# A change to a kernel

A Trainium2 kernel in raw Bass. Each change is traced through the code before it is run; then its result is given, and at the end why.

## The inputs

From the reference program:

~~~python
D_MODEL = 1024
BATCH = 1
SEQ = 256
DEPTH = 2
A_HEADS = 8
A_HEAD_DIM = 64
A_LATENT = 128
IDX_HEADS = 8
IDX_DIM = 32
TOPK_MAX = 256
Q_BLOCK = 128
R_HEADS = 4
R_DK = 128
R_DV = 128
R_CHUNK = 128
CONV_WIDTH = 31
P_HEADS = 8
P_NKEYS = 128
P_EXPERTS = P_NKEYS * P_NKEYS
P_QDIM = 256
P_TOPK = 16
P_TOKEN_BLOCK = 128
EPS = 1e-6
IN_SIZES = (A_HEADS * A_HEAD_DIM,
            A_LATENT,
            IDX_HEADS * IDX_DIM,
            IDX_DIM,
            IDX_HEADS,
            R_HEADS * R_DK,
            R_HEADS * R_DK,
            R_HEADS * R_DV,
            R_HEADS * R_DV)
W_IN_COLS = sum(IN_SIZES)
MIX_WIDTH = A_HEADS * A_HEAD_DIM + R_HEADS * R_DV
kernel_name = 'hybrid_dsa_retention_conformer_peer'
_drawn_inputs = setup_inputs
def setup_inputs(seed: int = 0) -> dict:
    key = jax.random.key(seed)
    ks = iter(jax.random.split(key, 32))
    n_even = (DEPTH + 1) // 2
    n_odd = DEPTH // 2
    D = D_MODEL
    def nrm(shape, scale):
        return jax.random.normal(next(ks), shape, jnp.float32) * scale
    def gain(shape):
        return 1.0 + nrm(shape, 0.01)
    return {
        'x': nrm((BATCH, SEQ, D), 1.0),
        'mix_norm_e': gain((n_even, D)),
        'w_in': nrm((n_even, D, W_IN_COLS), D ** -0.5),
        'kv_norm': gain((n_even, A_LATENT)),
        'w_uk': nrm((n_even, A_HEADS, A_LATENT, A_HEAD_DIM), A_HEAD_DIM ** -0.5),
        'w_uv': nrm((n_even, A_HEADS, A_LATENT, A_HEAD_DIM), A_LATENT ** -0.5),
        'w_o': nrm((n_even, MIX_WIDTH, D), MIX_WIDTH ** -0.5),
        'mix_norm_o': gain((n_odd, D)),
        'conv_w1': nrm((n_odd, D, 2 * D), D ** -0.5),
        'conv_b1': nrm((n_odd, 2 * D), 0.01),
        'conv_dw': nrm((n_odd, CONV_WIDTH, D), CONV_WIDTH ** -0.5),
        'conv_dw_b': nrm((n_odd, D), 0.01),
        'conv_ln_g': gain((n_odd, D)),
        'conv_ln_b': nrm((n_odd, D), 0.01),
        'conv_w2': nrm((n_odd, D, D), D ** -0.5),
        'conv_b2': nrm((n_odd, D), 0.01),
        'ffn_norm': gain((DEPTH, D)),
        'peer_wq': nrm((DEPTH, D, P_HEADS * P_QDIM), D ** -0.5),
        'peer_keys': nrm((DEPTH, 2, P_NKEYS, P_QDIM // 2), (P_QDIM // 2) ** -0.5),
        'peer_u': nrm((DEPTH, P_EXPERTS, D), D ** -0.5),
        'peer_v': nrm((DEPTH, P_EXPERTS, D), D ** -0.5),
        'final_norm': gain((D,)),
    }
def setup_inputs(seed=0):
    import zlib
    import numpy as np
    out = dict(_drawn_inputs(seed))
    spreads = {}
    factors = {'kv_norm': 8.0,
     'mix_norm_o': 8.0,
     'conv_b1': 8.0,
     'conv_dw_b': 5.412,
     'conv_ln_g': 8.0,
     'conv_ln_b': 8.0,
     'conv_b2': 7.175,
     'ffn_norm': 8.0,
     'peer_wq': 3.087,
     'peer_keys': 3.084,
     'peer_u': 3.387,
     'peer_v': 3.053,
     'final_norm': 5.512}
    for name, (base, spread) in spreads.items():
        noise = np.random.default_rng([zlib.crc32(name.encode()), seed]).standard_normal(out[name].shape)
        drawn = base * np.exp(spread * noise) if base else spread * noise
        out[name] = __import__('jax').numpy.asarray(drawn.astype(out[name].dtype))
    for name, factor in factors.items():
        out[name] = (out[name] * factor).astype(out[name].dtype)
    return out
~~~

## The kernel

This version passes the check below. Parts that the changes do not touch are left out, as marked.

~~~python
import concourse.bass as bass
from concourse import mybir
from contextlib import ExitStack
import numpy as np
P = 128
D = 1024
KD = D // P
TILES = 2
SEQ = TILES * P
LAYERS = 2
A_HEADS, A_DIM, LATENT = 8, 64, 128
I_HEADS, I_DIM = 8, 32
TOPK = SEQ // 4
R_HEADS, R_D = 4, 128
# ... lines 15 to 19 left out
C_QA = 0
C_CKV = C_QA + A_HEADS * A_DIM
C_QI = C_CKV + LATENT
C_KI = C_QI + I_HEADS * I_DIM
C_WI = C_KI + I_DIM
C_RQ = C_WI + I_HEADS
C_RK = C_RQ + R_HEADS * R_D
C_RV = C_RK + R_HEADS * R_D
C_RG = C_RV + R_HEADS * R_D
C_END = C_RG + R_HEADS * R_D
W_PARTS = [(C_CKV, C_RQ), (C_QA, C_CKV), (C_RQ, C_RK), (C_RK, C_RV), (C_RV, C_RG), (C_RG, C_END)]
RING = 16
AHEAD = 5
BATCH = 4
# ... lines 34 to 40 stand in the diff
LOWEST = -3e38
NORMS = [(0, 0), (0, 1), (1, 0), (1, 1), (2, 0), (3, 0), (2, 1), (3, 1), (4, 0), (4, 1)]
# ... lines 43 to 49 left out
CP_DW, CP_BA, CP_BG, CP_DWB, CP_G, CP_B = 0, KD * TAPS, KD * TAPS + KD, KD * TAPS + 2 * KD, KD * TAPS + 3 * KD, KD * TAPS + 4 * KD
CP = CP_B + KD
def hybrid_decoder_trunk_kernel(nc, x, gains, w_in, kv_norm, uk_t, uv_w, w_o, rot, decay,
# ... lines 53 to 63 left out
    with ctx:
        def sb(name, shape, dt=f32):
            return ctx.enter_context(nc.sbuf_tensor(name, shape, dt))
        def sem(name):
            return ctx.enter_context(nc.semaphore(name))
        ring = sb("ring", [P, RING, 2 * D])
        x_tok = sb("x_tok", [P, TILES, D])
        h_tok = sb("h_tok", [P, TILES, D])
        h_t = sb("h_t", [P, KD, P])
# ... lines 73 to 109 left out
        ring_flat = ring[:, :, :].rearrange("p r c -> p (r c)")
        at = [0]
        def in_ring(*dims):
            n = int(np.prod(dims))
            v = ring_flat[:, at[0]:at[0] + n]
            at[0] += n
            names = "abcd"[:len(dims)]
            sizes = {names[i]: dims[i] for i in range(len(dims) - 1)}
            return v if len(dims) == 1 else v.rearrange(f"p ({' '.join(names)}) -> p {' '.join(names)}", **sizes)
        w_part = [in_ring(KD, b - a) for a, b in W_PARTS]
        w_end = at[0]
        at[0] = 0
# ... lines 122 to 142 stand in the diff
        rg = in_ring(TILES, R_HEADS * R_D)
        ukt_sb = in_ring(4, LATENT)
        uvw_sb = in_ring(A_HEADS * A_DIM)
        c_tok = in_ring(TILES, LATENT)
        c_t = in_ring(SEQ)
        wi = in_ring(TILES, I_HEADS)
        rot_sb = in_ring(2, SEQ)
# ... lines 150 to 156 stand in the diff
        kvg = in_diag[:, 2 * SEQ:2 * SEQ + LATENT]
        ckv_raw = in_diag[:, 3 * SEQ:3 * SEQ + TILES * LATENT].rearrange("p (t c) -> p t c", t=TILES)
# ... lines 159 to 170 left out
        side = ctx.enter_context(nc.psum_tensor("side", [P, 4, 512], f32))
        side_flat = side[:, :, :].rearrange("p b c -> p (b c)")
# ... lines 173 to 176 left out
        pm = ctx.enter_context(nc.psum_tensor("pm", [P, 4 * 512], f32))
        x_loaded = [sem(f"x_loaded{t}") for t in range(TILES)]
        w_in_loaded = [sem(f"w_in_loaded{i}") for i in range(len(W_PARTS))]
        rot_loaded, uk_loaded, small_loaded, decay_loaded = sem("rot_loaded"), sem("uk_loaded"), sem("small_loaded"), sem("decay_loaded")
        const_ready = sem("const_ready")
        gain_loaded = [sem(f"gain_loaded{i}") for i in range(2)]
        norm_root, h_ready, h_t_ps, h_t_ready = sem("norm_root"), sem("h_ready"), sem("h_t_ps"), sem("h_t_ready")
        x_ready = sem("x_ready")
        bias_added = sem("bias_added")
        proj_ps = sem("proj_ps")
        proj_read = [sem(f"proj_read{b}") for b in range(4)]
        ckv_root, c_ready, c_t_ps, c_t_ready = sem("ckv_root"), sem("c_ready"), sem("c_t_ps"), sem("c_t_ready")
# ... lines 189 to 194 stand in the diff
        ql_ps, ql_ready = sem("ql_ps"), sem("ql_ready")
        logit_ps, logit_ready, expo_ready, prob_ready = sem("logit_ps"), sem("logit_ready"), sem("attn_exp"), sem("prob_ready")
        p_t_ps, p_t_ready, o_ps, o_ready, a_ps, a_ready = (sem(n) for n in ("p_t_ps", "p_t_ready", "o_ps", "o_ready", "a_ps", "a_ready"))
        wo_ps, wo_read = sem("wo_ps"), sem("wo_read")
        w_loaded = [sem(f"w_loaded{i}") for i in range(WBUF)]
        q_ps, q_t_ready, s_ps, s_read, topk_on = sem("q_ps"), sem("q_t_ready"), sem("s_ps"), sem("s_read"), sem("topk_on")
        lead_ready, gate_exp, picks_ready = sem("lead_ready"), sem("gate_exp"), sem("picks_ready")
        gathered = [sem(f"gathered{r}") for r in range(RING)]
        idx_copied, may_gather = sem("idx_copied"), sem("may_gather")
        dots_ready, act_ready, diag_ready, v_added, v_multiplied = (sem(n) for n in ("dots_ready", "act_ready", "diag_ready", "v_added", "v_multiplied"))
        acc_closed = sem("acc_closed")
        pw_ps, sig_ready, glu_ready = sem("pw_ps"), sem("sig_ready"), sem("glu_ready")
        conv_steps, mu_ps, yc_ready, ysq_ready, var_ps, root_ready, u_ready, zsig_ready, z_ready = (
            sem(n) for n in ("conv_steps", "mu_ps", "yc_ready", "ysq_ready", "var_ps", "root_ready", "u_ready", "zsig_ready", "z_ready"))
# ... lines 209 to 222 stand in the diff
        def head_slot(h):
            return (h % 2) * 2 + h // 2
        PROJ = [("ckv", 0, 0), ("ckv", 1, 0), ("qi", 0, 0), ("ki", 0, 0), ("qi", 1, 0), ("ki", 1, 0), ("qa", 0, 1), ("c_t", 0, 0),
                ("rq", 0, 2), ("rk", 0, 3), ("rv", 0, 4), ("rg", 0, 5),
                ("qa", 1, 1), ("rq", 1, 2), ("rk", 1, 3), ("rv", 1, 4), ("rg", 1, 5)]
        def job_of(kind, i=0):
            return next(n for n, (k, j, _) in enumerate(PROJ) if (k, j) == (kind, i))
        @block.sync
        def _(sp):
            for t in range(TILES):
                sp.dma_start(x_tok[:, t, :], x[t * P:(t + 1) * P, :]).then_inc(x_loaded[t], 16)
            sp.dma_start(gain[:, 0, :], gains[0:1, :].broadcast_to([P, D])).then_inc(gain_loaded[0], 16)
            sp.dma_start(gain[:, 1, :], gains[0:1, :].broadcast_to([P, D])).then_inc(gain_loaded[1], 16)
            for i, (a, b) in enumerate(W_PARTS):
                sp.dma_start(w_part[i], w_in_v[:, :, a:b]).then_inc(w_in_loaded[i], 16)
                if i == 0:
                    sp.dma_start(kvg, kv_norm.broadcast_to([P, LATENT])).then_inc(uk_loaded, 16)
                    sp.dma_start(ukt_sb, uk_t).then_inc(uk_loaded, 16)
                    sp.dma_start(uvw_sb, uv_w).then_inc(uk_loaded, 16)
                    sp.dma_start(rot_sb, rot).then_inc(rot_loaded, 16)
                    sp.dma_start(decay_sb[0], decay[:, :, 0:P]).then_inc(decay_loaded, 16)
            sp.dma_start(keys_sb[:, :, :, :], keys_t).then_inc(small_loaded, 16)
            sp.dma_start(chan_sb[:, :], chan).then_inc(small_loaded, 16)
            def load_gain(kind, e):
                g = GAIN_LOADS.index((kind, e))
                user, of = GAIN_LOADS[g - 2]
                sp.wait_ge(h_ready if user == "norm" else bias_added, of + 1)
                row = gains[NORMS[e][0]:NORMS[e][0] + 1, :] if kind == "norm" else b2
                sp.dma_start(gain[:, g % 2, :], row.broadcast_to([P, D])).then_inc(gain_loaded[g % 2], 16)
            def multiplied(n):
# ... lines 253 to 260 left out
                for t, first in enumerate(W_CONV):
                    if first <= n < first + KD:
                        return pw_ps, t * KD + n - first + 1
                    if first + KD <= n < first + KD + 4:
                        return w2_ps, t * 4 + n - first - KD + 1
            def load_chunks(view, first, end, start=0):
                for c in range(start, end):
                    n = first + c
                    if n >= WBUF:
                        sp.wait_ge(*multiplied(n - WBUF))
                    else:
                        sp.wait_ge(ret_s_ready, 1)
                    sp.dma_start(wbuf[:, n % WBUF, :, :], view[:, :, c * WCOLS:(c + 1) * WCOLS]) \
                      .then_inc(w_loaded[n % WBUF], 16)
            load_gain("norm", 2)
            load_gain("norm", 3)
            load_chunks(w_o_v, W_O[0], 2)
            sp.wait_ge(proj_ps, job_of("qa", 1) + 1)
            sp.dma_start(decay_sb[1], decay).then_inc(decay_loaded, 16)
            load_chunks(w_o_v, W_O[0], 4, 2)
            load_chunks(wq_v[0], W_PHASE[0], 6)
            load_chunks(w_o_v, W_O[1], 4)
            load_chunks(wq_v[0], W_PHASE[0] + 4, P_HEADS, 6)
# ... lines 284 to 286 left out
            load_chunks(w1_v, W_CONV[0], KD)
            load_gain("norm", 5)
            load_chunks(w2_v, W_CONV[0] + KD, 4)
# ... lines 290 to 300 left out
            for t in range(TILES):
                sp.wait_ge(h_ready, FIN + t + 1)
                sp.dma_start(out[t * P:(t + 1) * P, :], h_tok[:, t, :]).then_inc(stored, 16)
            sp.wait_ge(stored, 16 * TILES)
        @block.gpsimd
        def _(pool):
            pool.memset(ident[:, :], 1.0)
            pool.memset(zeros[:, :], 0.0)
            pool.memset(mean_w[:, :], 1.0 / D)
            pool.memset(eps[:, :], EPS)
            pool.iota(iota16[:, :], [[1, P_TOP]], base=0, channel_multiplier=0,
                      allow_small_or_imprecise_dtypes=True).then_inc(const_ready, 1)
# ... lines 313 to 318 stand in the diff
                    pool.wait_ge(ready, t + 1)
                    pool.affine_select(out=src[:, t, 0:s], in_=src[:, t, 0:s], compare_op=ALU.is_ge, fill=fill,
                                       base=P * t, pattern=[[-1, s]], channel_multiplier=1).then_inc(done, 1)
            def gathers(p):
                layer, t = p // 2, p % 2
                rounds = PICKS // RING
                with pool.Fori(0, rounds // 2) as i:
                    for half in range(2):
# ... lines 327 to 333 left out
                        for r in range(RING):
                            freed = r0 * RING + r + 1
# ... lines 336 to 342 stand in the diff
                                pool.wait_ge(gathered[r - AHEAD + RING], i * 32 + 16 * r0)
                            pool.sem_inc(may_gather, 1)
# ... lines 345 to 350 stand in the diff
        def _(act):
            def norm(e):
# ... lines 353 to 357 left out
                act.activation(h_tok[:, t, :], x_tok[:, t, :], ACT.Square, accum_out=ss[:, e:e + 1])
                act.drain()
                act.activation(root[:, e:e + 1], ss[:, e:e + 1], ACT.Sqrt, bias=eps[:, :], scale=1.0 / D).then_inc(norm_root, 1)
            def keep_h_t(e, dst):
                act.wait_ge(h_t_ps, e + 1)
                act.copy(dst, norm_at(e).rearrange("p (k c) -> p k c", k=KD)).then_inc(h_t_ready, 1)
# ... lines 364 to 368 left out
            def read(kind, t):
                n = job_of(kind, t)
                act.wait_ge(proj_ps, n + 1)
# ... lines 372 to 374 left out
            def keep_latents(t):
                ps, done = read("ckv", t)
                act.copy(ckv_raw[:, t, :], ps[:, 0:LATENT])
                act.mul(wi[:, t, :].rearrange("p (a b) -> p a b", a=4),
                        ps[:, LATENT:LATENT + I_HEADS].rearrange("p (b a) -> p a b", a=4), I_HEADS ** -0.5).then_inc(done, 1)
# ... lines 380 to 382 left out
                act.activation(c_root[:, t:t + 1], c_ss[:, t:t + 1], ACT.Sqrt, bias=eps[:, :], scale=1.0 / LATENT).then_inc(ckv_root, 1)
            def keep_index(t):
                ps, done = read("qi", t)
                act.copy(qi_t[:, :, columns(t)], ps[:, 0:2 * P].rearrange("p (k c) -> p k c", k=2)).then_inc(done, 1)
                ps, done = read("ki", t)
                act.copy(ki_t[:, columns(t)], ps[:, 0:P]).then_inc(done, 1)
            def relu_index(t):
                s = P * (t + 1)
                act.wait_ge(idx_ps, t + 1)
                act.activation(rel[t].rearrange("p (a c) -> p a c", a=4), side[:, :, 0:2 * s], ACT.Relu).then_inc(rel_ready, 1)
            def keep_qa(t):
                ps, done = read("qa", t)
                act.copy(qa_t[:, :, columns(t)], ps[:, :].rearrange("p (k c) -> p k c", k=4)).then_inc(done, 1)
            def keep_rv(t):
                ps, done = read("rv", t)
                act.copy(rv[:, t, :], ps[:, :]).then_inc(done, 1)
            def gate_of_retention(t):
                n = job_of("rg", t)
                act.wait_ge(proj_ps, n + 1)
                act.activation(rg[:, t, :], pm[:, (n % 4) * 512:(n % 4) * 512 + 512], ACT.Sigmoid).then_inc(rg_sig, 1)
            def root_of_group_norm(t):
                g = slice(t * R_HEADS, (t + 1) * R_HEADS)
                act.wait_ge(gn_var, t + 1)
                act.activation(gn_root[:, g], gn_mv[:, g, 1:2].rearrange("p g s -> p (g s)"), ACT.Sqrt, bias=eps[:, :]).then_inc(gn_rooted, 1)
            def keep_retained(t):
                act.wait_ge(b_t_ps, t + 1)
                act.copy(mix_t[t][:, 4:8, :], b_t_at[t].rearrange("p (k c) -> p k c", k=4)).then_inc(b_t_ready, 1)
            def keep_absorbed(t):
                act.wait_ge(ql_ps, t + 1)
                act.copy(ql_t[t].rearrange("p (b c) -> p b c", b=2), absorbed_ps[t]).then_inc(ql_ready, 1)
            def exp_logits(t):
                act.wait_ge(logit_ready, t + 1)
                act.activation(logit[t], logit[t], ACT.Exp).then_inc(expo_ready, 1)
# ... lines 416 to 424 stand in the diff
            keep_latents(1)
# ... lines 426 to 428 left out
            keep_qa(0)
# ... lines 430 to 449 stand in the diff
                u = p * P_HEADS + b
# ... lines 451 to 481 left out
            def gate_of_glu(t, n):
                c = n % 4
                act.wait_ge(pw_ps, t * KD + n + 1)
                act.wait_ge(glu_ready, t * KD + n + 1)
                act.activation(gate_sig[:, c, :], pm[:, c * 512 + P:c * 512 + 2 * P], ACT.Sigmoid,
                               bias=chan_sb[:, CP_BG + n:CP_BG + n + 1]).then_inc(sig_ready, 1)
            def conv_norm(t):
# ... lines 489 to 491 left out
                act.activation(rstd_y[:, :], pm[:, P:2 * P], ACT.Sqrt, bias=eps[:, :]).then_inc(root_ready, 1)
                act.wait_ge(u_ready, t + 1)
# ... lines 494 to 504 stand in the diff
            expert_round(0, 0)
# ... lines 506 to 540 left out
        def _(dve):
# ... lines 542 to 562 left out
            def rotary(t, j):
                n = job_of(("rq", "rk")[j], t)
                dve.wait_ge(proj_ps, n + 1)
                dve.wait_ge(rot_loaded, 16)
                ps = pm[:, (n % 4) * 512:(n % 4) * 512 + 512].rearrange("p (i a c) -> p i a c", i=2, a=2)
                tok = slice(t * P, (t + 1) * P)
                cos, sin = (rot_sb[:, w, tok].unsqueeze(1).broadcast_to([P, 2, P]) for w in range(2))
                for a in range(2):
                    dve.tensor_tensor(rot_cos[:, a, :, :], ps[:, :, a, :], cos, ALU.mult)
                    last = dve.tensor_tensor(rot_sin[:, a, :, :], ps[:, :, 1 - a, :], sin, ALU.mult)
                last.then_inc(proj_read[n % 4], 1)
                dve.drain()
                dve.tensor_tensor(rqk[:, j, :, 0, tok], rot_cos[:, 0, :, :], rot_sin[:, 0, :, :], ALU.subtract)
                dve.tensor_tensor(rqk[:, j, :, 1, tok], rot_cos[:, 1, :, :], rot_sin[:, 1, :, :], ALU.add).then_inc(rot_ready, 1)
                dve.drain()
            def swish_of_retention(t):
                n = job_of("rg", t)
                dve.wait_ge(rg_sig, t + 1)
                dve.tensor_tensor(rg[:, t, :], pm[:, (n % 4) * 512:(n % 4) * 512 + 512], rg[:, t, :], ALU.mult) \
                    .then_inc(proj_read[n % 4], 1)
# ... lines 583 to 590 left out
            def take_top(t):
                s = P * (t + 1)
                dve.wait_ge(causal_ready, t + 1)
                for _ in range(TOPK // 8):
                    dve.max(best8, score[:, t, 0:s])
                    dve.drain()
                    dve.match_replace(score[:, t, 0:s], best8, score[:, t, 0:s], TAKEN)
                    dve.drain()
                dve.tensor_scalar(mask[:, t, 0:s], score[:, t, 0:s], TAKEN, OFF, ALU.not_equal, ALU.mult).then_inc(taken_ready, 1)
            def decay_scores(t):
                dve.wait_ge(ret_s_ps, t + 1)
                dve.wait_ge(decay_loaded, 16 * (t + 1))
                w = P * (t + 1)
                dve.tensor_tensor(s_t[t].rearrange("p (b h) c -> p b h c", b=2),
                                  retention_ps[t][:, :, 0:2 * w].rearrange("p b (h c) -> p b h c", h=2),
                                  decay_sb[t].rearrange("p (b h) c -> p b h c", b=2), ALU.mult).then_inc(ret_s_ready, 1)
            def group_norm(t):
                ps = retained_ps[t]
                of_tile = slice(t * R_HEADS, (t + 1) * R_HEADS)
                dve.wait_ge(ret_ps, t + 1)
                for h in range(R_HEADS):
                    dve.bn_stats(gn_stat[:, t * R_HEADS + h, :], ps[:, h * R_D:(h + 1) * R_D])
                dve.drain()
                for h in range(R_HEADS):
                    last = dve.bn_aggr(gn_mv[:, t * R_HEADS + h, :], gn_stat[:, t * R_HEADS + h, :])
                last.then_inc(gn_var, 1)
                dve.wait_ge(gn_rooted, t + 1)
                dve.reciprocal(gn_rstd[:, of_tile], gn_root[:, of_tile])
                dve.drain()
                for h in range(R_HEADS):
                    g = t * R_HEADS + h
                    dve.tensor_scalar(b_tok[t][:, h * R_D:(h + 1) * R_D], ps[:, h * R_D:(h + 1) * R_D],
                                      gn_mv[:, g, 0:1], gn_rstd[:, g:g + 1], ALU.subtract, ALU.mult)
                dve.drain()
                dve.tensor_tensor(b_tok[t], b_tok[t], rg[:, t, :], ALU.mult).then_inc(b_ready, 1)
            def logits(t):
                s = P * (t + 1)
                lg = logit[t].rearrange("p (h s) -> p h s", h=A_HEADS)
                dve.wait_ge(logit_ps, t + 1)
                dve.wait_ge(mask_ready, t + 1)
                dve.scalar_tensor_tensor(out=lg, in0=logits_at[t].rearrange("p (h s) -> p h s", h=A_HEADS),
                                         scalar=A_DIM ** -0.5, in1=mask[:, t, 0:s].unsqueeze(1).broadcast_to([P, A_HEADS, s]),
                                         op0=ALU.mult, op1=ALU.add)
                dve.drain()
                dve.tensor_reduce(row_max, lg, AX.X, ALU.max)
                dve.drain()
                dve.tensor_tensor(lg, lg, row_max.unsqueeze(2).broadcast_to([P, A_HEADS, s]), ALU.subtract).then_inc(logit_ready, 1)
            def probs(t):
                s = P * (t + 1)
                lg = logit[t].rearrange("p (h s) -> p h s", h=A_HEADS)
                dve.wait_ge(expo_ready, t + 1)
                dve.tensor_reduce(row_sum, lg, AX.X, ALU.add)
                dve.drain()
                dve.reciprocal(row_inv, row_sum)
                dve.drain()
                dve.tensor_tensor(lg, lg, row_inv.unsqueeze(2).broadcast_to([P, A_HEADS, s]), ALU.mult).then_inc(prob_ready, 1)
                dve.drain()
# ... lines 648 to 652 left out
                    dve.drain().then_inc(x_ready, 1)
            index_scores(0)
# ... lines 655 to 673 stand in the diff
                t, pair = p % 2, range(2)
                both = [(b, j) for b in pair for j in range(2)]
                side = {(b, j): ps_s[:, b, j * P:(j + 1) * P] for b, j in both}
                flat = [cand[:, b, :, :].rearrange("p a b -> p (a b)") for b in pair]
                for b in pair:
                    dve.wait_ge(s_ps, i * 2 + (p * P_HEADS + b + 1))
                    dve.sem_inc(topk_on, 1)
                    for j in range(2):
                        dve.max(top_v[:, b, j, 0:8], side[b, j])
# ... lines 683 to 759 left out
            def close_sum(p):
                dve.wait_ge(acc_closed, p + 1)
                dve.tensor_copy(x_tok[:, p % 2, HALF:D], acc).then_inc(x_ready, 1)
# ... lines 763 to 769 left out
            def conv_quad(t, q):
                tiles = range(4 * q, 4 * q + 4)
                for c in tiles:
                    dve.wait_ge(sig_ready, t * KD + c + 1)
# ... lines 774 to 776 left out
                for w in range(TAPS):
                    for c in tiles:
                        src, dst = glu[:, c, w:w + P], y_t[:, c, :]
                        tap = chan_sb[:, CP_DW + c * TAPS + w:CP_DW + c * TAPS + w + 1]
                        if w == 0:
                            dve.wait_ge(glu_ready, 4 + t * KD + c + 1)
# ... lines 783 to 802 left out
            def conv_out(t):
# ... lines 804 to 807 left out
                for c in range(4):
                    n = 4 * t + c
                    dve.wait_ge(w2_ps, n + 1)
                    xs = x_tok[:, t, c * WCOLS:(c + 1) * WCOLS]
                    dve.tensor_tensor(xs, xs, pm[:, c * 512:c * 512 + WCOLS], ALU.add)
# ... lines 813 to 821 stand in the diff
                add_projected(1, c)
            heads(0, 2)
# ... lines 824 to 857 left out
        def _(pe):
# ... lines 859 to 864 left out
            def product(dst, lhs, rhs):
                for k in range(KD):
                    last = pe.matmul(dst, lhs(k), rhs(k), start=(k == 0), stop=(k == KD - 1))
                return last
# ... lines 869 to 873 left out
            def project(kind, t):
                n = job_of(kind, t)
                part = PROJ[n][2]
                pe.wait_ge(w_in_loaded[part], 16)
                if n >= 4:
                    pe.wait_ge(proj_read[n % 4], n // 4)
                ps, w, h = pm[:, (n % 4) * 512:(n % 4) * 512 + 512], w_part[part], h_in[t]
                if kind == "ckv":
                    product(ps[:, 0:LATENT], lambda k: h[:, k, :], lambda k: w[:, k, 0:LATENT])
                    c0 = C_WI - C_CKV
                    last = product(ps[:, LATENT:LATENT + I_HEADS], lambda k: h[:, k, :], lambda k: w[:, k, c0:c0 + I_HEADS])
                elif kind == "qi":
                    c0 = C_QI - C_CKV
# ... lines 887 to 895 stand in the diff
                elif kind in ("rq", "rk"):
                    for i in range(2):
                        for a in range(2):
                            c0 = i * 2 * R_D + a
                            last = product(ps[:, (2 * i + a) * P:(2 * i + a + 1) * P], lambda k: w[:, k, c0:c0 + 2 * R_D - 1:2],
                                           lambda k: h[:, k, :])
                else:
                    last = product(ps[:, :], lambda k: h[:, k, :], lambda k: w[:, k, :])
                last.then_inc(proj_ps, 1)
            def transpose_latents():
                n = job_of("c_t", 0)
                pe.wait_ge(proj_read[n % 4], n // 4)
# ... lines 908 to 910 left out
                last.then_inc(proj_ps, 1)
            def index_products(t):
                s = P * (t + 1)
                pe.wait_ge(proj_read[job_of("qi", t) % 4], job_of("qi", t) // 4 + 1)
                pe.wait_ge(proj_read[job_of("ki", t) % 4], job_of("ki", t) // 4 + 1)
                if t:
                    pe.wait_ge(rel_ready, t)
                for h in range(I_HEADS):
                    rows = slice((h % 4) * I_DIM, (h % 4 + 1) * I_DIM)
                    c0 = (h // 4) * s
# ... lines 921 to 927 stand in the diff
                        rows = slice(b * 64, b * 64 + 64)
                        for n, s in enumerate((t, 0)[:t + 1]):
                            c0 = (h // 2) * P * (t + 1) + n * P
                            for a in range(2):
                                last = pe.matmul(retention_ps[t][:, b, c0:c0 + P],
                                                 rqk[rows, 1, h // 2, a, s * P:(s + 1) * P], rqk[rows, 0, h // 2, a, t * P:(t + 1) * P],
                                                 start=(a == 0), stop=(a == 1))
                last.then_inc(ret_s_ps, 1)
            def retain(t):
# ... lines 937 to 942 stand in the diff
                    last = pe.matmul(dst, s_t[t][:, head_slot(h), 0:P], rv[:, t, v], start=True, stop=(t == 0))
                    if t:
                        last = pe.matmul(dst, s_t[t][:, head_slot(h), P:2 * P], rv[:, 0, v], start=False, stop=True)
                last.then_inc(ret_ps, 1)
            def transpose_retained(t):
                pe.wait_ge(b_ready, t + 1)
                for h in range(R_HEADS):
                    last = pe.transpose(b_t_at[t][:, h * P:(h + 1) * P], b_tok[t][:, h * R_D:(h + 1) * R_D], ident[:, :])
# ... lines 951 to 957 stand in the diff
                    rows = slice((h % 2) * A_DIM, (h % 2 + 1) * A_DIM)
                    last = pe.matmul(absorbed_ps[t][:, h % 2, (h // 2) * P:(h // 2 + 1) * P], ukt_sb[rows, h // 2, :],
                                     qa_t[rows, h // 2, t * P:(t + 1) * P], start=True, stop=True)
                last.then_inc(ql_ps, 1)
            def logit_products(t):
                s = P * (t + 1)
# ... lines 964 to 970 stand in the diff
                last.then_inc(logit_ps, 1)
# ... lines 972 to 990 stand in the diff
                last.then_inc(a_ps, 1)
            def chunk(n):
                pe.wait_ge(w_loaded[n % WBUF], 16 * (n // WBUF + 1))
# ... lines 994 to 999 stand in the diff
                project(kind, t)
            index_products(0)
# ... lines 1002 to 1032 stand in the diff
                await_h_t((2, 3, 5, 7)[p])
                if p == 0:
# ... lines 1035 to 1071 left out
            def close_sum(p):
                pe.matmul(acc, zeros[:, :], x_tok[:, p % 2, HALF:D], start=False, stop=True).then_inc(acc_closed, 1)
            def conv_in(t, c):
                w = chunk(W_CONV[t] + c)
                pe.wait_ge(glu_ready, t * KD + c + 1)
# ... lines 1077 to 1080 left out
            def conv_mean(t):
                pe.wait_ge(conv_steps, (t + 1) * KD * TAPS)
                product(pm[:, 0:P], lambda k: mean_w[:, :], lambda k: y_t[:, k, :]).then_inc(mu_ps, 1)
            def conv_variance(t):
                pe.wait_ge(ysq_ready, t + 1)
                product(pm[:, P:2 * P], lambda k: mean_w[:, :], lambda k: z_t[:, k, :]).then_inc(var_ps, 1)
            def conv_out(t, c):
                pe.wait_ge(z_ready, t + 1)
                w = chunk(W_CONV[t] + KD + c)
                dst = pm[:, c * 512:c * 512 + WCOLS]
                product(dst, lambda k: z_t[:, k, :], lambda k: w[:, k, :]).then_inc(w2_ps, 1)
            norm_h_t(2)
# ... lines 1093 to 1099 stand in the diff
            expert_round(0, 0, lambda b: output_product(1, b))
            heads(0, 3)
# ... lines 1102 to 1176 left out
~~~

## The check

Each version is built for the chip and then run in the instruction-level simulator with its race detector on. The run must end, and the outputs must be finite and agree with the reference within bounds. A version can fail by a data race, a semaphore race, a deadlock, NaN or inf, wrong values, a read of memory that it has not written, or a refusal by the build. The simulator fills memory that was never written with NaN and refuses most reads of bytes that still belong to an earlier tile.

## Change 1, to the kernel above

~~~diff
--- before.py
+++ after.py
@@ -34,7 +34,7 @@
 HALF = D // 2
 WCOLS = 256
 WBUF = 2
-FIRST_FREE = 8
+FIRST_FREE = 7
 MASKED = -(2.0 ** 126)
 TAKEN = -(2.0 ** 127)
 OFF = -1e30
@@ -122,21 +122,22 @@
         rel = [in_ring(I_HEADS * P * (t + 1)) for t in range(TILES)]
         at[0] = 0
         logit, p_t, o_t = [in_ring(A_HEADS * P)], [in_ring(1, A_HEADS * P)], [in_ring(A_HEADS * P)]
+        at[0] = 0
+        p_t.append(in_ring(2, A_HEADS * P))
+        o_t.append(in_ring(A_HEADS * P))
         assert at[0] <= KD * (C_RQ - C_CKV)
         decay_sb = [wbuf[:, 0, :, :].rearrange("p k c -> p (k c)")[:, 0:R_HEADS * P].rearrange("p (h c) -> p h c", h=R_HEADS)]
         at[0] = KD * (C_RQ - C_CKV)
         decay_sb.append(in_ring(R_HEADS, 2 * P))
-        at[0] = FIRST_FREE * 2 * D
         ql_t = [h_tok[:, 0, :], in_ring(A_HEADS * P)]
-        s_t = [h_tok[:, 1, 0:R_HEADS * P].rearrange("p (h c) -> p h c", h=R_HEADS), in_ring(R_HEADS, 2 * P)]
-        b_tok = [h_tok[:, 1, R_HEADS * P:2 * R_HEADS * P], in_ring(R_HEADS * R_D)]
         logit.append(in_ring(A_HEADS * SEQ))
-        p_t.append(in_ring(2, A_HEADS * P))
-        o_t.append(ql_t[1])
-        assert at[0] <= w_end
+        assert at[0] <= KD * (C_RQ - C_CKV + C_CKV)
+        assert w_end - 2 * KD * R_HEADS * R_D >= FIRST_FREE * 2 * D
         at[0] = w_end
         qa_t = in_ring(4, SEQ)
         qi_t = in_ring(2, SEQ)
+        s_t = [h_tok[:, 1, 0:R_HEADS * P].rearrange("p (h c) -> p h c", h=R_HEADS), qa_t]
+        b_tok = [h_tok[:, 1, R_HEADS * P:2 * R_HEADS * P], qi_t.rearrange("p a c -> p (a c)")]
         ki_t = in_ring(SEQ)
         rqk = in_ring(2, 2, 2, SEQ)
         rv = in_ring(TILES, R_HEADS * R_D)
@@ -150,7 +151,8 @@
         score = in_ring(TILES, SEQ)
         assert at[0] <= RING * 2 * D, at[0]
         h_in = [conv_buf[:, t * D:(t + 1) * D].rearrange("p (k c) -> p k c", k=KD) for t in range(TILES)]
-        mix_t = h_in
+        mix_t = [h_in[0], h_in[0]]
+        ki_w = h_t
         in_diag = diag[:, :, :].rearrange("p k c -> p (k c)")
         rot_cos = onehot[:, 0, :, :, :].rearrange("p a b c -> p (a b c)").rearrange("p (a i c) -> p a i c", a=2, i=2)
         rot_sin = in_diag[:, 0:2 * SEQ].rearrange("p (a i c) -> p a i c", a=2, i=2)
@@ -189,6 +191,7 @@
         idx_ps, rel_ready, score_ready, causal_ready = sem("idx_ps"), sem("rel_ready"), sem("score_ready"), sem("causal_ready")
         taken_ready, mask_ready = sem("taken_ready"), sem("mask_ready")
         rot_ready = sem("rot_ready")
+        ki_copied = sem("ki_copied")
         rg_sig = sem("rg_sig")
         ret_s_ps, ret_s_ready, ret_ps = sem("ret_s_ps"), sem("ret_s_ready"), sem("ret_ps")
         gn_var, gn_rooted, b_ready, b_t_ps, b_t_ready = sem("gn_var"), sem("gn_rooted"), sem("b_ready"), sem("b_t_ps"), sem("b_t_ready")
@@ -209,14 +212,14 @@
         w2_ps = sem("w2_ps")
         stored = sem("stored")
         block = ctx.enter_context(nc.Block())
-        retention_ps = [side[:, 0:2, :], pm[:, 0:1024].rearrange("p (b c) -> p b c", b=2)]
-        retained_ps = [side_flat[:, 1024:1536], pm[:, 0:512]]
-        b_t_at = [side_flat[:, 1536:2048], pm[:, 512:1024]]
+        retention_ps = [side[:, 0:2, :], pm[:, 512:1536].rearrange("p (b c) -> p b c", b=2)]
+        retained_ps = [side_flat[:, 1024:1536], pm[:, 1536:2048]]
+        b_t_at = [side_flat[:, 0:512], pm[:, 0:512]]
         absorbed_ps = [side[:, 0:2, :], pm[:, 1024:2048].rearrange("p (b c) -> p b c", b=2)]
         logits_at = [side_flat[:, 0:A_HEADS * P], pm[:, 0:A_HEADS * SEQ]]
         p_t_at = [side_flat[:, 1024:2048], pm[:, :]]
-        o_at = [side_flat[:, 0:1024], pm[:, 0:1024]]
-        a_at = [side_flat[:, 1024:1536], pm[:, 1024:1536]]
+        o_at = [side_flat[:, 0:1024], pm[:, 512:1536]]
+        a_at = [side_flat[:, 1536:2048], pm[:, 1536:2048]]
         wo_at = [[side_flat[:, c * 512:c * 512 + WCOLS] for c in range(4)], [pm[:, c * 512:c * 512 + WCOLS] for c in range(4)]]
         def norm_at(e):
             return side_flat[:, 1024:2048] if e == 2 else pm[:, 1024:2048] if e == 1 else pm[:, 0:1024]
@@ -313,6 +316,12 @@
             pool.wait_ge(const_ready, 1)
             pool.affine_select(out=ident[:, :], in_=ident[:, :], compare_op=ALU.is_equal, fill=0.0, base=0,
                                pattern=[[-1, P]], channel_multiplier=1).then_inc(const_ready, 1)
+            c0 = C_KI - C_CKV
+            pool.wait_ge(w_in_loaded[0], 16)
+            for k in range(KD):
+                last = pool.tensor_copy(ki_w[:, k, :].rearrange("p (g c) -> p g c", g=4),
+                                        w_part[0][:, k, c0:c0 + I_DIM].unsqueeze(1).broadcast_to([P, 4, I_DIM]))
+            last.then_inc(ki_copied, 1)
             for t in range(TILES):
                 s = P * (t + 1)
                 for src, ready, fill, done in ((score, score_ready, MASKED, causal_ready), (mask, taken_ready, OFF, mask_ready)):
@@ -336,7 +345,7 @@
                             pool.wait_ge(v_added, i * (2 * RING) + freed)
                             pool.wait_ge(v_multiplied, i * (2 * RING) + freed)
                             if p == 0 and half == 0 and r == FIRST_FREE:
-                                pool.wait_ge(a_ready, 2)
+                                pool.wait_ge(b_t_ready, 2)
                             if r >= AHEAD:
                                 pool.wait_ge(gathered[r - AHEAD], i * 32 + 16 * (r0 + 1))
                             elif p or half:
@@ -345,6 +354,7 @@
                             pool.indirect_dma_start(ring[:, r, :], None, table[layer],
                                                     bass.IndirectOffsetOnAxis(idx_now[:, half, r:r + 1], 0)) \
                                 .then_inc(gathered[r], 16)
+            pool.wait_ge(a_ready, 2)
             for p in range(2 * LAYERS):
                 gathers(p)
         @block.scalar
@@ -416,9 +426,10 @@
             def keep_probs(t):
                 act.wait_ge(p_t_ps, t + 1)
                 act.copy(p_t[t], p_t_at[t].rearrange("p (s c) -> p s c", s=t + 1)).then_inc(p_t_ready, 1)
-            def keep_attended(t):
+            def keep_latent_sums(t):
                 act.wait_ge(o_ps, t + 1)
                 act.copy(o_t[t], o_at[t]).then_inc(o_ready, 1)
+            def keep_attended(t):
                 act.wait_ge(a_ps, t + 1)
                 act.copy(mix_t[t][:, 0:4, :], a_at[t].rearrange("p (k c) -> p k c", k=4)).then_inc(a_ready, 1)
             keep_latents(0)
@@ -430,20 +441,18 @@
             ps, done = read("c_t", 0)
             act.copy(c_t, ps[:, 0:SEQ]).then_inc(done, 1)
             relu_index(1)
+            keep_absorbed(0)
+            exp_logits(0)
             keep_rv(0)
             gate_of_retention(0)
+            keep_probs(0)
             keep_qa(1)
+            keep_latent_sums(0)
             root_of_group_norm(0)
-            keep_absorbed(0)
+            keep_attended(0)
             keep_retained(0)
-            exp_logits(0)
-            keep_rv(1)
-            gate_of_retention(1)
-            keep_probs(0)
-            keep_attended(0)
             keep_absorbed(1)
-            root_of_group_norm(1)
-            keep_retained(1)
+            exp_logits(1)
             def keep_input(e):
                 keep_h_t(e, h_t[:, :, :])
             def keep_query(p, i, b):
@@ -494,11 +503,15 @@
                 act.activation(z_t[:, :, :], y_t[:, :, :], ACT.Sigmoid).then_inc(zsig_ready, 1)
             norm(2)
             keep_input(2)
-            exp_logits(1)
             keep_queries(0, 0)
             keep_probs(1)
+            keep_rv(1)
+            keep_latent_sums(1)
             keep_attended(1)
             gate_exps(0, 0)
+            gate_of_retention(1)
+            root_of_group_norm(1)
+            keep_retained(1)
             keep_queries(0, 1)
             gate_exps(0, 1)
             keep_queries(0, 2)
@@ -655,19 +668,16 @@
             take_top(0)
             index_scores(1)
             rotary(0, 0)
+            take_top(1)
             rotary(0, 1)
-            take_top(1)
+            logits(0)
+            probs(0)
             swish_of_retention(0)
             decay_scores(0)
             group_norm(0)
             rotary(1, 0)
-            rotary(1, 1)
-            logits(0)
-            probs(0)
-            swish_of_retention(1)
-            decay_scores(1)
             add_projected(0, 0)
-            group_norm(1)
+            logits(1)
             for c in range(1, 4):
                 add_projected(0, c)
             def heads(p, i):
@@ -813,9 +823,12 @@
                 dve.drain().then_inc(x_ready, 1)
             dve.wait_ge(const_ready, 2)
             norm(2)
-            logits(1)
             probs(1)
+            rotary(1, 1)
             heads(0, 0)
+            decay_scores(1)
+            swish_of_retention(1)
+            group_norm(1)
             heads(0, 1)
             expert_round(0, 0)
             for c in range(4):
@@ -887,9 +900,8 @@
                     for i in range(2):
                         last = product(ps[:, i * P:(i + 1) * P], lambda k: w[:, k, c0 + i * P:c0 + (i + 1) * P], lambda k: h[:, k, :])
                 elif kind == "ki":
-                    c0 = C_KI - C_CKV
-                    for g in range(4):
-                        last = product(ps[g * I_DIM:(g + 1) * I_DIM, 0:P], lambda k: w[:, k, c0:c0 + I_DIM], lambda k: h[:, k, :])
+                    pe.wait_ge(ki_copied, 1)
+                    last = product(ps[:, 0:P], lambda k: ki_w[:, k, :], lambda k: h[:, k, :])
                 elif kind == "qa":
                     for i in range(4):
                         last = product(ps[:, i * P:(i + 1) * P], lambda k: w[:, k, i * P:(i + 1) * P], lambda k: h[:, k, :])
@@ -921,7 +933,6 @@
                     last = pe.matmul(side[:, h % 4, c0:c0 + s], qi_t[rows, h // 4, t * P:(t + 1) * P], ki_t[rows, 0:s], start=True, stop=True)
                 last.then_inc(idx_ps, 1)
             def retention_scores(t):
-                pe.wait_ge(rel_ready, 2)
                 pe.wait_ge(rot_ready, 2 * (t + 1))
                 for b in range(2):
                     for h in (b, b + 2):
@@ -937,6 +948,8 @@
                 pe.wait_ge(ret_s_ready, t + 1)
                 n = job_of("rv", t)
                 pe.wait_ge(proj_read[n % 4], n // 4 + 1)
+                if t:
+                    pe.wait_ge(a_ready, t + 1)
                 for h in range(R_HEADS):
                     dst = retained_ps[t][:, h * R_D:(h + 1) * R_D]
                     v = slice(h * R_D, (h + 1) * R_D)
@@ -951,7 +964,11 @@
                 last.then_inc(b_t_ps, 1)
             def absorb(t):
                 pe.wait_ge(uk_loaded, 48)
-                pe.wait_ge(ret_s_ready, t + 1)
+                if t:
+                    for b in (2, 3):
+                        pe.wait_ge(proj_read[b], 3)
+                else:
+                    pe.wait_ge(rel_ready, 2)
                 n = job_of("qa", t)
                 pe.wait_ge(proj_read[n % 4], n // 4 + 1)
                 for h in range(A_HEADS):
@@ -964,7 +981,9 @@
                 n = job_of("c_t", 0)
                 pe.wait_ge(proj_read[n % 4], n // 4 + 1)
                 pe.wait_ge(ql_ready, t + 1)
-                pe.wait_ge(b_t_ready, t + 1)
+                if t:
+                    for b in (0, 1):
+                        pe.wait_ge(proj_read[b], 4)
                 for h in range(A_HEADS):
                     q0 = (h % 2) * 4 * P + (h // 2) * P
                     last = pe.matmul(logits_at[t][:, h * s:(h + 1) * s], ql_t[t][:, q0:q0 + P], c_t[:, 0:s], start=True, stop=True)
@@ -972,19 +991,25 @@
             def transpose_probs(t):
                 s = P * (t + 1)
                 pe.wait_ge(prob_ready, t + 1)
+                if t:
+                    pe.wait_ge(rot_ready, 4)
                 for k in range(t + 1):
                     for h in range(A_HEADS):
                         c0 = (k * A_HEADS + h) * P
                         last = pe.transpose(p_t_at[t][:, c0:c0 + P], logit[t][:, h * s + k * P:h * s + (k + 1) * P], ident[:, :])
                 last.then_inc(p_t_ps, 1)
-            def attend(t):
+            def latent_sums(t):
                 pe.wait_ge(p_t_ready, t + 1)
                 for half in range(2):
                     for k in range(t + 1):
                         last = pe.matmul(o_at[t][:, half * 512:(half + 1) * 512], c_tok[:, k, :], p_t[t][:, k, half * 512:(half + 1) * 512],
                                          start=(k == 0), stop=(k == t))
                 last.then_inc(o_ps, 1)
+            def attended_values(t):
                 pe.wait_ge(o_ready, t + 1)
+                if t:
+                    n = job_of("rv", t)
+                    pe.wait_ge(proj_read[n % 4], n // 4 + 1)
                 for h in range(A_HEADS):
                     last = pe.matmul(a_at[t][(h % 2) * A_DIM:(h % 2 + 1) * A_DIM, (h // 2) * P:(h // 2 + 1) * P],
                                      uvw_sb[:, h * A_DIM:(h + 1) * A_DIM], o_t[t][:, h * P:(h + 1) * P], start=True, stop=True)
@@ -994,6 +1019,7 @@
                 return wbuf[:, n % WBUF, :, :]
             def output_product(t, c):
                 pe.wait_ge(a_ready, t + 1)
+                pe.wait_ge(b_t_ready, t + 1)
                 w = chunk(W_O[t] + c)
                 product(wo_at[t][c], lambda k: mix_t[t][:, k, :], lambda k: w[:, k, :]).then_inc(wo_ps, 1)
             for kind, t in (("ckv", 0), ("ckv", 1), ("qi", 0), ("ki", 0), ("qi", 1), ("ki", 1)):
@@ -1002,31 +1028,28 @@
             project("qa", 0)
             transpose_latents()
             index_products(1)
-            for kind in ("rq", "rk", "rv", "rg"):
-                project(kind, 0)
+            project("rq", 0)
+            absorb(0)
+            project("rk", 0)
+            logit_products(0)
+            project("rv", 0)
+            project("rg", 0)
+            transpose_probs(0)
             retention_scores(0)
             project("qa", 1)
+            pe.wait_ge(ret_s_ready, 1)
+            latent_sums(0)
             retain(0)
             project("rq", 1)
-            absorb(0)
-            project("rk", 1)
+            attended_values(0)
             transpose_retained(0)
-            logit_products(0)
-            project("rv", 1)
-            project("rg", 1)
-            transpose_probs(0)
-            attend(0)
-            for b in range(4):
-                pe.wait_ge(proj_read[b], sum(1 for n in range(len(PROJ)) if n % 4 == b))
-            retention_scores(1)
             absorb(1)
             output_product(0, 0)
-            retain(1)
-            output_product(0, 1)
-            output_product(0, 2)
-            transpose_retained(1)
-            output_product(0, 3)
             logit_products(1)
+            for c in range(1, 4):
+                output_product(0, c)
+            pe.wait_ge(logit_ready, 2)
+            project("rk", 1)
             def await_h_t(e):
                 pe.wait_ge(h_t_ready, e + 1)
             def heads_start(p):
@@ -1093,7 +1116,14 @@
             heads_start(0)
             heads(0, 0)
             transpose_probs(1)
-            attend(1)
+            pe.wait_ge(p_t_ready, 2)
+            project("rv", 1)
+            latent_sums(1)
+            attended_values(1)
+            retention_scores(1)
+            project("rg", 1)
+            retain(1)
+            transpose_retained(1)
             open_sum(0)
             heads(0, 1)
             heads(0, 2)
~~~

### Trace

1. Diff, hunk by hunk.
- FIRST_FREE goes from 8 to 7.
- Ring views: `p_t[1]` and `o_t[1]` go to ring 0. `ql_t[1]` and `logit[1]` follow `decay_sb[1]`. `s_t[1]` is `qa_t` and `b_tok[1]` is `qi_t`.
- `mix_t` is `h_in[0]` twice, and `ki_w` is `h_t`.
- `ki_copied` is a new semaphore.
- PSUM views: the retention, retained, b_t, o and a banks move.
- Pool: copies the ki weights, waits `b_t_ready` 2 at slot 7, and waits `a_ready` 2 before all gathers.
- ACT: `keep_attended` is split, and tile 1 work moves after `norm(2)`.
- DVE: `logits(1)` moves earlier. `rotary(1,1)`, `decay_scores(1)`, `swish(1)` and `group_norm(1)` move around `heads(0, 0)`.
- PE: ki becomes one product, waits change, and the order is interleaved anew.

2. Ring offsets in fp32 elements. The parts are 424, 512, 512, 512, 512 and 512 columns times 8. part0 is 0..3392, qa 3392..7488, rq 7488..11584, rk 11584..15680, rv 15680..19776 and rg 19776..23872. `logit[0]` is 0..1024, `p_t[0]` 1024..2048 and `o_t[0]` 2048..3072. `p_t[1]` is 0..2048 and `o_t[1]` 2048..3072. `decay_sb[1]` is 3392..4416, `ql_t[1]` 4416..5440 and `logit[1]` 5440..7488. The asserts hold: 3072 <= 3392, 7488 <= 8*936 = 7488, and 15680 >= 7*2048 = 14336.

3. ki. Pool waits `w_in_loaded[0]` 16 and copies eight [128, 4, 32] blocks, SBUF to SBUF, which is legal. PE waits `ki_copied` 1. M = 128 gives the four replicas as before. `h_t` is next written by `keep_input(2)`, which depends on later PE work. `logit[0]` overwrites part0 only after ki 1, hence after the copy.

4. Projection counts. Jobs: qa0 6, c_t 7, rq0 8, rk0 9, rv0 10, rg0 11, qa1 12, rq1 13, rk1 14, rv1 15, rg1 16. The new PE order keeps this sequence, so `proj_ps` waits of n+1 still mean job n.

5. Tile 0 in `side`. `absorb(0)` writes banks 0 and 1 after `rel_ready` 2. `logit_products(0)` follows `ql_ready` 1. `transpose_probs(0)` takes banks 2 and 3, free since relu. `retention_scores(0)` writes banks 0 and 1 after `prob_ready` 1, so DVE has read the logits. `latent_sums(0)` follows `ret_s_ready` 1. `retain(0)` uses bank 2 after `p_t_ready` 1, and `attended_values(0)` bank 3. `transpose_retained(0)` uses bank 0 after `o_ready` 1. Output products wait for `a_ready` and `b_t_ready`, and bank 2 was released through `b_ready`. These all close.

6. Tile 1 in `pm`. `absorb(1)` uses banks 2 and 3. It waits `proj_read[2]` >= 3 (qi0, qa0, rv0) and `proj_read[3]` >= 3 (ki0, c_t, rg0). `logit_products(1)` waits banks 0 and 1 at 4: ckv0, qi1, rq0, qa1 and ckv1, ki1, rk0, rq1. rk1 uses bank 2 after `logit_ready` 2. `transpose_probs(1)` waits `rot_ready` 4. rv1 uses bank 3 after `p_t_ready` 2. `latent_sums(1)` uses banks 1 and 2. `attended_values(1)` uses bank 3 after `proj_read[3]` >= 4. `retention_scores(1)` reuses banks 1 and 2 after `o_ready` 2. rg1 uses bank 0, `retain(1)` bank 3 after `a_ready` 2, and `transpose_retained(1)` bank 0 after the swish read, through `b_ready`. No bank conflict appears.

7. Can the new order deadlock? DVE runs `probs(1)`, `rotary(1, 1)`, `heads(0, 0)`. PE runs `heads(0, 0)`, then the transposes. ACT serves `keep_queries(0, 0)` first and `gate_exps(0, 0)` after `keep_attended(1)`. That needs `prob_ready` 2 and `rot_ready` 4, both given before DVE enters `heads(0, 0)`. `swish_of_retention(1)` needs `rg_sig` 2, after `gate_exps(0, 0)`. No cycle in the printed lines.

8. Buffers. `mix_t[1]` in `h_in[0]` is written after `a_ps` 2. PE completes matmuls in program order, as the Trainium skill's TensorE page states, so the tile 0 output products have read it by then. `h_in[1]` stays for rk1, rv1 and rg1. `qa_t` is last read by `absorb(1)` and `qi_t` by `index_products(1)`, both earlier on PE than `ret_s_ps` 2.

9. Gathers. Slot r covers 2048r..2048r+2048. Slots 0 to 6 end at 14336, within rk. `a_ready` 2 implies that rk1, `logit[1]`, `p_t[1]` and `o_t[1]` are consumed. Slots 7 to 15 wait `b_t_ready` 2, which implies rv1, rg1 and the retention of tile 1 are done. What of `decay_sb[1]` at 3392..4416? It lies in slot 1 (2048..4096) and slot 2 (4096..6144), both below FIRST_FREE.

10. Its reader is `decay_scores(1)`: `dve.wait_ge(ret_s_ps, t + 1)`, then a multiply by `decay_sb[t]`. Before the change it stood ahead of `heads(0, 0)` on DVE, so any gather that needs picks came later. Now it stands after `heads(0, 0)`. The new guard `pool.wait_ge(a_ready, 2)` follows `a_ps` 2, and PE issues `attended_values(1)` before `retention_scores(1)`. So the guard can pass before `ret_s_ps` reaches 2.

11. Do other waits close it? Round 0 uses the 16 picks of head 0, and `heads(0, 0)` covers heads 0 and 1. Its picks exist before DVE reaches `decay_scores(1)`. Slot 1 also waits on `v_added` and `v_multiplied` at 2, and something seeds these before the first round. The seeding and the `picks_ready` wait are left out, so an order through a DVE seed cannot be excluded. No printed line provides one. The `b_t_ready` wait comes only at r = 7, after the slot 1 and 2 gathers are issued.

12. Weighing. The gathers into slots 1 and 2 write bytes 3392..4416 (in elements) while DVE may still have to read the decay factors for tile 1. If unordered, the race detector reports it whichever lands first, before wrong values could show in an output. The rest of the rearrangement closes. The forecast is a data race on `decay_sb[1]`, with the left-out seed waits as the remaining doubt.

Verdict before the run: it fails with a data race (chance of passing: 27 in 100).

### Result

The version failed with a data race.

~~~text
RaceCondition: Single-core race (core 0)
WRITE(ring) without proper synchronization with prior op READ(ring) which is DVE instruction #155, but this WRITE is only synchronized with DVE instructions through #153. The current op is SDMA packets on SWDGE queue 0 (qPoolDynamic) engines 0,1,2,3,4,5,6,7,8,9,10,11,12,13,14,15 (#1 on engine 0).
Prior Instruction I-3466 : DVE TensorTensor wait:S[decay_loaded]>=32 out=[dt.float32@ring_set+23872:[[32768, 128], [1, 1024]]] in=[dt.float32@pm_set+512:[[2048, 128], [1, 1024]], dt.float32@ring_set+3392:[[32768, 128], [1, 1024]]] op=AluOpType.mult  update:S[ret_s_ready]++1
Current Instruction I-294 :  PL DMACopy out=[dt.float32@ring_set+2048:[[32768, 128], [1, 2048]]] in=[dt.float32@experts0_dram_set:[[2048, 16384], [1, 2048]], dt.uint32@idx_now_set+1:[[32, 128], [1, 1]], R[Pool_last_index_292]] queue=qPoolDynamic mode=Copy oob_is_err=True cce_op=AluOpType.bypass single_packet=False ant_dge_precooked=False  update:S[gathered1]+=16
~~~

## Trying a fix

Steps 9 to 11 found this. DVE #155, I-3466, is `decay_scores(1)` reading `decay_sb[1]` at ring 3392; I-294 is the slot 1 gather writing 2048..4096, ordered only through DVE #153. Pool must also wait for `ret_s_ready` 2, incremented by that read, before slots 1 and 2.

~~~diff
--- before.py
+++ after.py
@@ -356,4 +356,5 @@
                                 .then_inc(gathered[r], 16)
             pool.wait_ge(a_ready, 2)
+            pool.wait_ge(ret_s_ready, 2)
             for p in range(2 * LAYERS):
                 gathers(p)
~~~

`ret_s_ready` reaches 2 only when the multiply in `decay_scores(1)` completes, so both gathers over 3392..4416 follow its read. No printed producer of that count needs a gather: PE issues `retention_scores(1)` after `attended_values(1)`, and DVE comes from `heads(0, 0)`. A deadlock would need a left-out wait on Pool inside `heads(0, 0)`, which is unlikely. Slots from 7 on keep `b_t_ready` 2. A second, hidden race in left-out lines is the main risk. Chance of passing: 78 in 100.

The patched version passed the check.

The run confirms that the reported race is gone and that no second fault showed in the simulator; the patched version was not run on a chip. The patch cures the fault. It orders slot 0, elements 0 to 2047, more than needed. By the printed code the same wait at `r == 1` for `p == 0` and `half == 0` would spare slot 0; that version was not run. The forecast's doubt about a left-out wait inside `heads(0, 0)` did not come true.

## Why change 1 failed

The rule is from the message and the code: a gather needs a semaphore path from the last reader on another engine of each byte it overwrites. Before the change `decay_scores(1)` stood ahead of `heads(0, 0)` on DVE, so the picks themselves protected the factors; this is inferred, since the wait of the gathers for the picks is among the left-out lines. A chip can be harmed too: no semaphore path orders the gather after DVE's read here, so expert rows could replace decay factors. That damage is not run.

The trace in hindsight. The forecast was right. Steps 9 to 11 decided it: the address of `decay_sb[1]`, the moved reader, and a guard that passes too early. Step 11 left open whether the unprinted seeding of `v_added` and `v_multiplied` or the `picks_ready` wait closes the gap. The message settles that for slot 1: they do not. Slot 2 was not reported separately.

To carry over. When a reader is moved behind the instructions whose results release a DMA into shared memory, list each tensor it reads in that memory and check that the guard of each overwriting slot follows that read. A guard tied to another consumer's completion covers it only if that completion is itself ordered after the read.
